# A change to a kernel

A Trainium2 kernel in raw Bass. Each change is traced through the code before it is run; then its result is given, and at the end why.

## The inputs

From the reference program:

~~~python
D_MODEL = 2048
BATCH = 1
SEQ = 256
DEPTH = 2
N_MIXERS = 2
HEAD_DIM = 128
FOX_HEADS = D_MODEL // HEAD_DIM
DIFF_HEADS = D_MODEL // (2 * HEAD_DIM)
D_FF = 256 * ((8 * D_MODEL // 3 + 255) // 256)
CONV_WIDTH = 3
NUM_BUCKETS = 32
MAX_DISTANCE = 128
Q_BLOCK = 128
NORM_EPS = 1e-6
SUBLN_EPS = 1e-5
N_FOX = (DEPTH + 1) // 2
N_DIFF = DEPTH // 2
kernel_name = "hybrid_fox_diffattn_convffn"
_drawn_inputs = setup_inputs
def setup_inputs(seed: int = 0) -> dict:
    key = jax.random.key(seed)
    ks = jax.random.split(key, 20)
    n = jax.random.normal
    D, F = D_MODEL, D_FF
    return {
        "x": n(ks[0], (BATCH, SEQ, D), jnp.float32),
        "attn_norm": 1.0 + 0.02 * n(ks[1], (DEPTH, D), jnp.float32),
        "ffn_norm": 1.0 + 0.02 * n(ks[2], (DEPTH, D), jnp.float32),
        "final_norm": 1.0 + 0.02 * n(ks[3], (D,), jnp.float32),
        "fox_w_in": n(ks[4], (N_FOX, D, 4 * D + FOX_HEADS), jnp.float32) * D ** -0.5,
        "fox_b_f": jax.random.uniform(ks[5], (N_FOX, FOX_HEADS), jnp.float32, 1.0, 4.0),
        "fox_qk_norm": 1.0 + 0.02 * n(ks[6], (N_FOX, 2, HEAD_DIM), jnp.float32),
        "fox_w_out": n(ks[7], (N_FOX, D, D), jnp.float32) * D ** -0.5,
        "diff_w_in": n(ks[8], (N_DIFF, D, 3 * D), jnp.float32) * D ** -0.5,
        "diff_lambda": 0.1 * n(ks[9], (N_DIFF, 4, HEAD_DIM), jnp.float32),
        "diff_subln": 1.0 + 0.02 * n(ks[10], (N_DIFF, 2 * HEAD_DIM), jnp.float32),
        "diff_w_out": n(ks[11], (N_DIFF, D, D), jnp.float32) * D ** -0.5,
        "rel_bias": 0.5 * n(ks[12], (NUM_BUCKETS, DIFF_HEADS, 2), jnp.float32),
        "ffn_w_in": n(ks[13], (DEPTH, D, 2 * F), jnp.float32) * D ** -0.5,
        "ffn_conv_w": n(ks[14], (DEPTH, CONV_WIDTH, F), jnp.float32) * CONV_WIDTH ** -0.5,
        "ffn_conv_b": 0.02 * n(ks[15], (DEPTH, F), jnp.float32),
        "ffn_w_out": n(ks[16], (DEPTH, F, D), jnp.float32) * F ** -0.5,
    }
def setup_inputs(seed=0):
    import zlib
    import numpy as np
    out = dict(_drawn_inputs(seed))
    spreads = {}
    factors = {'attn_norm': 2.865,
     'final_norm': 2.94,
     'fox_qk_norm': 8.0,
     'diff_subln': 5.34,
     'ffn_conv_b': 3.455}
    for name, (base, spread) in spreads.items():
        noise = np.random.default_rng([zlib.crc32(name.encode()), seed]).standard_normal(out[name].shape)
        drawn = base * np.exp(spread * noise) if base else spread * noise
        out[name] = __import__('jax').numpy.asarray(drawn.astype(out[name].dtype))
    for name, factor in factors.items():
        out[name] = (out[name] * factor).astype(out[name].dtype)
    return out
~~~

## The kernel

This version passes the check below. Parts that the changes do not touch are left out, as marked.

~~~python
import math
from contextlib import ExitStack
import numpy as np
import concourse.bass as bass
import concourse.mybir as mybir
F32 = mybir.dt.float32
F32R = mybir.dt.float32r
ALU = mybir.AluOpType
ACT = mybir.ActivationFunctionType
AX = mybir.AxisListType
P = 128
SEQ = 256
TT = SEQ // P
D = 2048
DC = D // P
HEADS = D // P
F = 256 * ((8 * D // 3 + 255) // 256)
FC = F // P
# ... lines 19 to 21 left out
BLOCK = 256
UK = 4
RING = 4
PAIRS = D // BLOCK
D_SIZES = [UK] * (DC // UK)
OUT_UNITS = 12
F_SIZES = [UK] * (FC - 3 * OUT_UNITS) + [UK - 1] * (UK * OUT_UNITS - FC)
UD = len(D_SIZES)
assert sum(F_SIZES) == FC and len(F_SIZES) == OUT_UNITS and UD == RING and OUT_UNITS % RING == 0
SCORES = SEQ + P
# ... lines 32 to 34 left out
SCALE = P ** -0.5
LAMBDA_INIT = 0.8 - 0.6 * math.exp(-0.3 * 1)
LINE = SEQ + P
FFN_BLOCKS = F // BLOCK
FOX_UNITS, DIFF_UNITS, GU_UNITS = 4 * UD, 3 * UD, 2 * UD
U_FOX = 0
U_FOX_OUT = U_FOX + PAIRS * FOX_UNITS
U_GU = [U_FOX_OUT + PAIRS * UD]
U_DOWN = [U_GU[0] + FFN_BLOCKS * GU_UNITS]
U_DIFF = U_DOWN[0] + PAIRS * OUT_UNITS
U_DIFF_OUT = U_DIFF + PAIRS * DIFF_UNITS
U_GU.append(U_DIFF_OUT + PAIRS * UD)
U_DOWN.append(U_GU[1] + FFN_BLOCKS * GU_UNITS)
UNITS = U_DOWN[1] + PAIRS * OUT_UNITS
# ... lines 49 to 54 stand in the diff
FIRST_SPLITS = [1, 3, 4, 5]
VTILES = 1 + 2 * DEPTH
def v_conv(layer, tap):
    return VROWS * (1 + 2 * layer) + FC * tap
# ... lines 59 to 71 left out
def trunk(nc, x, attn_norm, ffn_norm, final_norm, fox_w_in, fox_b_f, fox_qk_norm, fox_w_out, diff_w_in, diff_lambda,
# ... lines 73 to 76 left out
    def sb(name, shape, dtype=F32, at=None):
        size = 4 * int(np.prod(shape[1:]))
        if at is None:
            at = top[0]
            top[0] += (size + 31) // 32 * 32
# ... lines 82 to 93 stand in the diff
    rstd = sb("rstd", [P, SEQ])
    rstd_col = sb("rstd_col", [P, TT])
# ... lines 96 to 99 left out
    mean_sq = sb("mean_sq", [P, 2, SEQ])
    small = sb("small", [P, 32])
# ... lines 102 to 109 stand in the diff
    q_raw = sb("q_raw", [P, 2, SEQ])
    k_raw = sb("k_raw", [P, 2, SEQ])
# ... lines 112 to 114 left out
    gate = sb("gate", [P, 2, SEQ])
# ... lines 116 to 124 left out
    values = sb("values", [P, TT, BLOCK])
    mask = sb("mask", [P, SCORES])
    c_col = sb("c_col", [P, TT, HEADS])
# ... lines 128 to 131 left out
    f_raw = sb("f_raw", [P, DC, HEADS])
    f_work = sb("f_work", [HEADS, 4, SEQ])
    table = sb("table", [BUCKETS + 1, LINE])
    rel = sb("rel", [BUCKETS + 1, HEADS])
# ... lines 136 to 143 stand in the diff
    region_top = max(attention_top, top[0])
    assert region_top <= nc.sbuf_usable_end, (region_top, nc.sbuf_usable_end)
    final_g = sb("final_g", [P, 2, SEQ], at=tokens_at + 4 * DC * SEQ)
    def pb(name, shape):
        return ctx.enter_context(nc.psum_tensor(name, shape, F32))
    acc = [pb("acc_even", [P, 2, 512]), pb("acc_odd", [P, 2, 512])]
# ... lines 150 to 153 left out
    def sem(name):
        return ctx.enter_context(nc.semaphore(name))
    landed = [sem(f"landed{s}") for s in range(RING)]
# ... lines 157 to 162 stand in the diff
    misc_landed = sem("misc_landed")
# ... lines 164 to 198 left out
    line_ready = sem("line_ready")
    line_stored = sem("line_stored")
# ... lines 201 to 229 left out
    g_ready = sem("g_ready")
# ... lines 231 to 234 left out
    up_ready = sem("up_ready")
    product = sem("product")
    hidden_hi_ready = sem("hidden_hi_ready")
    hidden_ready = sem("hidden_ready")
# ... lines 239 to 269 left out
        for layer in range(DEPTH):
# ... lines 271 to 282 left out
    def _(pool):
# ... lines 284 to 289 left out
        pool.memset(heads_hi[:, :, 0:P].bitcast(F32), 0.0).then_inc(f_zero, 1)
        pool.memset(heads_lo[:, :, 0:P].bitcast(F32), 0.0).then_inc(f_zero, 1)
# ... lines 292 to 302 left out
        pool.dma_start(line_dram.ap(), lines[:, :]).then_inc(line_stored, 16)
        pool.wait_ge(line_stored, 16)
# ... lines 305 to 308 left out
    @block.tensor
# ... lines 310 to 325 stand in the diff
            pe.wait_ge(lo_ready, RING + const + 1 + i * stride)
# ... lines 327 to 336 stand in the diff
            for m in range(2):
                mm = pe.matmul(sum_ps[:, 0:SEQ], ones[:, :], square_sum[:, m, :], start=(m == 0), stop=(m == 1))
            mm.then_inc(sums_ready, 1)
        def norm_column(stage):
            pe.wait_ge(rstd_ready, stage + 1)
            for t in range(TT):
                mm = pe.matmul(out_ps[:, t:t + 1], rstd[0:1, t * P:(t + 1) * P], ones[0:1, 0:1], start=True, stop=True)
            mm.then_inc(col_ready, 1)
        pe.wait_ge(x_landed, 16)
        def turn_x(b):
            if b >= 2:
                pe.wait_ge(x_updated, b - 1)
            for m in range(2):
                for t in range(TT):
                    mm = pe.transpose(score_ps[:, b % 2, m * SEQ + t * P:m * SEQ + (t + 1) * P],
                                      x_rows[:, t, (2 * b + m) * P:(2 * b + m + 1) * P], identity[:, :])
            mm.then_inc(x_t, 1)
# ... lines 354 to 371 left out
        def turn_probs(p, n, heads):
# ... lines 373 to 376 left out
            mm.then_inc(probs_turned, 1)
        def attend(p, n, heads):
            pe.wait_ge(probs_t_ready, p + 1 + n)
            for j in range(2):
# ... lines 381 to 383 left out
                mm = pe.matmul(out_ps[:, j * SEQ + P:(j + 1) * SEQ], values[:, 1, j * P:(j + 1) * P],
                               probs_t[:, src, SEQ:SCORES], start=False, stop=True)
            mm.then_inc(attended_ps, 1)
        def fox_pair(i, first):
            u = U_FOX
            if not first:
                fox_scores(i - 1)
            for j in range(UD):
                if first:
                    if j < UD - 1:
                        turn_x(2 * j + 2)
                        turn_x(2 * j + 3)
# ... lines 396 to 402 stand in the diff
                    pe.wait_ge(misc_landed, 48)
# ... lines 404 to 409 left out
                pe.wait_ge(line_ready, 1)
# ... lines 411 to 417 stand in the diff
                    if first:
                        pe.wait_ge(f_lo, 1)
                        pe.wait_ge(rstd_col_ready, 1)
                        for k in range(DC):
                            o = out_ps[:, 0:SEQ]
                            pe.matmul(o, heads_hi[:, k, 0:P], in_hi[:, k, :], start=(k == 0), stop=False)
                            pe.matmul(o, heads_hi[:, k, 0:P], in_lo[:, k, :], start=False, stop=False)
                            mm = pe.matmul(o, heads_lo[:, k, 0:P], in_hi[:, k, :], start=False, stop=(k == DC - 1))
                        mm.then_inc(f_mult, 1)
# ... lines 427 to 435 left out
                    attend(i - 1, 0, 2)
# ... lines 437 to 443 stand in the diff
                    pe.matmul(sum_ps[:, :], ones[:, :], squares[:, :, :].rearrange("p m t -> p (m t)"),
                              start=True, stop=True).then_inc(k_sums, 1)
            for j in range(UD):
                if j == 0:
                    pe.wait_ge(drained, B_FOX + 4 * i + 2)
                unit_tokens(u + 12 + j, i, FOX_UNITS, UK * j, UK, DC - 1, 1)
                if j == 0 and first:
                    pe.wait_ge(f_step, 5)
                    for t in range(TT):
                        mm = pe.transpose(out_ps[:, t * HEADS:(t + 1) * HEADS], f_work[:, 3, t * P:(t + 1) * P],
                                          identity[0:HEADS, 0:HEADS])
                    mm.then_inc(f_t, 1)
# ... lines 456 to 458 left out
        def attention_out(u, blocks_drained, in0, stage, turned, last_pair):
            def two_blocks(i, first):
                for b in range(2):
                    for j in range(UD):
                        if j == 0 and first:
                            pe.wait_ge(drained, blocks_drained)
                        elif j == 0:
                            pe.wait_ge(x_updated, PAIRS * stage + 2 * i + b - 1)
                        if first and b == 0:
# ... lines 468 to 470 left out
                                turn_probs(PAIRS - 1, in0, turned)
# ... lines 472 to 478 stand in the diff
        def fox_last():
# ... lines 480 to 482 left out
        def feed_forward(layer):
            stage = 1 + 2 * layer
            def hidden_block(i, first):
                for g in range(2):
                    for j in range(UD):
                        if j == 0 and first:
                            pe.wait_ge(x_updated, PAIRS * stage + PAIRS - 1 + g)
                        elif j == 0:
# ... lines 491 to 497 stand in the diff
            with pe.Fori(1, FFN_BLOCKS) as i:
                hidden_block(i, False)
            def two_blocks(i, last):
                for b in range(2):
                    k = 0
                    for j, nk in enumerate(F_SIZES):
                        if j == 0 and isinstance(i, int):
                            pe.wait_ge((g_ready, up_ready)[b], FFN_BLOCKS * (layer + 1))
                        elif j == 0:
# ... lines 507 to 514 stand in the diff
                                final_turn(2 * i)
                            elif not isinstance(i, int):
# ... lines 517 to 520 left out
        def final_turn(n):
            pe.wait_ge(final_scaled, n + 1)
            for t in range(TT):
                for m in range(2):
                    mm = pe.transpose(out_ps[:, t * BLOCK + m * P:t * BLOCK + (m + 1) * P],
                                      final_g[:, m, t * P:(t + 1) * P], identity[:, :])
            mm.then_inc(final_t, 1)
        feed_forward(0)
        def diff_scores(p):
            pe.wait_ge(drained, B_DIFF + 3 * p + 2)
            for j in range(2):
                for q, keys, o in ((1, SEQ, 0), (0, P, SEQ)):
                    mm = pe.matmul(score_ps[:, j, o:o + keys], q_raw[:, j, q * P:(q + 1) * P], k_raw[:, j, 0:keys],
                                   start=True, stop=True)
            mm.then_inc(scores_done, 1)
        def subln_sums(p):
            pe.wait_ge(sub_squared, p + 1)
            for m in range(2):
                mm = pe.matmul(sum_ps[:, 0:SEQ], ones[:, :], squares[:, m, :], start=(m == 0), stop=(m == 1))
            mm.then_inc(sub_sums, 1)
        def diff_head(i, first):
            u = U_DIFF
            if not first:
                diff_scores(i - 1)
            for j in range(UD):
                if j == 0 and first:
                    pe.wait_ge(x_updated, PAIRS * 2 + PAIRS - 1)
                elif j == 0:
# ... lines 549 to 555 stand in the diff
                if j == 0 and first:
# ... lines 557 to 563 stand in the diff
                    turn_probs(i - 1, PAIRS, 1)
                if j == 2 and not first:
                    attend(i - 1, PAIRS, 1)
            for j in range(UD):
                if j == 0:
                    pe.wait_ge(drained, B_DIFF + 3 * i + 1)
                unit_tokens(u + 8 + j, i, DIFF_UNITS, UK * j, UK, DC - 1, 0)
# ... lines 571 to 586 left out
    def _(act):
# ... lines 588 to 597 left out
        for layer in range(DEPTH):
            taps = ffn_conv_w[layer].rearrange("w (c p) -> (w c) p", p=P)
            act.dma_start(vector_rows[0:2 * FC, 1 + 2 * layer, :], taps[0:2 * FC, :]).then_inc(rows_landed, 16)
            act.dma_start(vector_rows[0:FC, 2 + 2 * layer, :], taps[2 * FC:3 * FC, :]).then_inc(rows_landed, 16)
# ... lines 602 to 609 left out
        def split(const, i, stride, nk):
            s = const % RING
# ... lines 612 to 617 stand in the diff
            act.activation(log, mean, ACT.Ln).then_inc(sems["log"], 1)
            act.wait_ge(sems["log"], count)
# ... lines 620 to 622 left out
        def norm(stage):
            guess_rstd(token_norm, stage + 1, 1)
        def residual_pair(stage, b, g_column):
            act.wait_ge(x_updated, PAIRS * stage + 1 + b)
            act.wait_ge(sum_updated, (PAIRS + 1) * stage + 1 + b)
            act.activation(squares[:, :, :], residual[:, bass.ds(2 * b, 2), :], ACT.Square).then_inc(squared, 1)
            for m in range(2):
                ins = act.activation(in_hi[:, bass.ds(2 * b + m, 1), :], residual[:, bass.ds(2 * b + m, 1), :],
                                     ACT.Copy, scale=vectors[:, bass.ds(2 * b + (g_column + m), 1)])
            ins.then_inc(in_hi_ready, 1)
# ... lines 633 to 639 left out
        act.activation(small[:, 2:4], acc[1][:, 1, 0:2], ACT.Exp).then_inc(lam_exp, 1)
        act.wait_ge(misc_landed, 48)
        act.wait_ge(f_zero, 2)
        act.activation(heads_hi[:, :, 0:HEADS], f_raw[:, :, :], ACT.Copy).then_inc(f_hi, 1)
        def exponents(p, n):
            act.wait_ge(max_done, p + 1 + n)
            for j in range(2):
                act.activation(expd[:, j, 0:SEQ], logits[:, j, 0:SEQ], ACT.Exp, bias=neg_max[:, j:j + 1],
                               accum_out=exp_sum[:, j:j + 1])
                ins = act.activation(expd[:, j, SEQ:SCORES], logits[:, j, SEQ:SCORES], ACT.Exp,
                                     bias=neg_max[:, 2 + j:3 + j], accum_out=exp_sum[:, 2 + j:3 + j])
            ins.then_inc(exp_done, 1)
        def copy_probs(p, n, heads):
            act.wait_ge(probs_turned, p + 1 + n)
            act.activation(probs_t[:, 0:heads, :], score_ps[:, 0:heads, 0:SCORES], ACT.Copy).then_inc(probs_t_ready, 1)
        def heads_part(p, n):
            act.wait_ge(attended_done, p + 1 + n)
            act.activation(heads_hi[:, bass.ds(2 * p, 2), :], attended[:, :, :], ACT.Copy).then_inc(heads_hi_ready, 1)
# ... lines 658 to 663 stand in the diff
                    exponents(i - 1, 0)
                if j == 4:
                    act.wait_ge(drained, B_FOX + 1 + 4 * i)
                    act.activation(squares[:, :, :], q_raw[:, :, :], ACT.Square).then_inc(q_squared, 1)
# ... lines 668 to 673 left out
                if j == 8:
                    act.wait_ge(drained, B_FOX + 2 + 4 * i)
                    act.activation(squares[:, :, :], k_raw[:, :, :], ACT.Square).then_inc(k_squared, 1)
# ... lines 677 to 714 left out
        def feed_forward(layer):
            stage = 1 + 2 * layer
            n0 = FFN_BLOCKS * layer
# ... lines 718 to 723 stand in the diff
                    if j == 4:
                        act.wait_ge(g_ready, n0 + 1 + i)
                        for m in range(2):
                            ins = act.activation(conv[:, m, :], g_pad[:, m, 0:SEQ], ACT.Copy,
                                                 scale=vectors[:, bass.ds(2 * i + (v_conv(layer, 0) + m), 1)])
                        ins.then_inc(tap0, 1)
                    if j == 6:
                        act.wait_ge(tap2, n0 + 1 + i)
                        for m in range(2):
                            ins = act.activation(conv[:, m, :], conv[:, m, :], ACT.Gelu,
                                                 bias=vectors[:, bass.ds(2 * i + (v_conv(layer, 3) + m), 1)])
                        ins.then_inc(gelu_done, 1)
                act.wait_ge(product, n0 + 1 + i)
                act.activation(hidden_hi[:, bass.ds(2 * i, 2), :], up[:, :, :], ACT.Copy).then_inc(hidden_hi_ready, 1)
            hidden_block(0, True)
            with act.Fori(1, FFN_BLOCKS) as i:
                hidden_block(i, False)
            act.preload_act_table_set("natural_log_exp_and_others")
            def two_blocks(i, last):
                for b in range(2):
                    for j in range(OUT_UNITS):
                        if not (last and b == 1 and j >= OUT_UNITS - RING):
                            split(U_DOWN[layer] + RING + b * OUT_UNITS + j, i, 2 * OUT_UNITS,
                                  F_SIZES[(j + RING) % OUT_UNITS])
                    if layer < DEPTH - 1:
                        residual_pair(stage + 1, 2 * i + b, V_ATTN + DC * (layer + 1))
# ... lines 750 to 758 left out
        def final_pair(n):
# ... lines 760 to 763 left out
            for m in range(2):
                ins = act.activation(final_g[:, m, :], residual[:, bass.ds(2 * n + m, 1), :].rearrange("p a t -> p (a t)"),
                                     ACT.Copy, scale=vectors[:, bass.ds(2 * n + (V_FINAL + m), 1)])
            ins.then_inc(final_scaled, 1)
# ... lines 768 to 772 left out
            guess_rstd(sub_norm_sems, p + 1, 1)
# ... lines 774 to 779 stand in the diff
                    if j == 0:
# ... lines 781 to 811 left out
    def _(dve):
# ... lines 813 to 819 left out
        def two_wide(row):
            return row[:, None, :].to_broadcast((P, 2, SEQ))
        def residual_pair(stage, b, g_column, update):
            update(b).then_inc(x_updated, 1)
            finish_pair(stage, b, g_column)
        def finish_pair(stage, b, g_column):
            n = PAIRS * stage
            dve.wait_ge(squared, n + 1 + b)
            dve.wait_ge(sum_updated, (PAIRS + 1) * stage + 1 + b)
            dve.tensor_tensor(square_sum[:, :, :], square_sum[:, :, :], squares[:, :, :], ALU.add)\
               .then_inc(sum_updated, 1)
            if g_column is None:
# ... lines 832 to 834 left out
            for m in range(2):
                chunk = bass.ds(2 * b + m, 1)
                ins = dve.scalar_tensor_tensor(in_lo[:, chunk, :], residual[:, chunk, :],
# ... lines 838 to 847 stand in the diff
            dve.tensor_scalar(mean_sq[:, 0:wide, :], sums, 1.0 / n, epsilon, ALU.mult, ALU.add)\
               .then_inc(sems["mean"], 1)
        def finish_rstd(sems, count, dst, wide, done):
            sq, mean, first = (t[:, 0:wide, :] for t in (logs, mean_sq, guess))
            dve.wait_ge(sems["guess_sq"], count)
            dve.scalar_tensor_tensor(mean, sq, -0.5, mean, ALU.mult, ALU.mult).then_inc(sems["half"], 1)
            dve.wait_ge(sems["half"], count)
            dve.scalar_tensor_tensor(dst, mean, 1.5, first, ALU.add, ALU.mult).then_inc(done, 1)
            dve.wait_ge(done, count)
        def norm(stage):
            dve.wait_ge(sums_ready, stage + 1)
            dve.memset(square_sum[:, :, :], 0.0).then_inc(sum_updated, 1)
            take_mean(token_norm, 1, D, NORM_EPS)
            finish_rstd(token_norm, stage + 1, rstd[:, None, :], 1, rstd_ready)
# ... lines 862 to 873 stand in the diff
            dve.wait_ge(x_t, b + 1)
# ... lines 875 to 879 left out
        dve.tensor_copy(vectors[:, :], acc[1][:, 0, 0:VTILES * VROWS]).then_inc(vectors_ready, 1)
        dve.wait_ge(vectors_ready, 1)
        lam = vectors[:, V_LAM:V_LAM + 4].rearrange("p (a b) -> p a b", b=2)
        dve.tensor_tensor(small[:, 0:2], lam[:, :, 0], lam[:, :, 1], ALU.mult).then_inc(lam_prod, 1)
        dve.tensor_scalar(scaled[:, 0:1], vectors[:, V_QK:V_QK + 1], SCALE, None, ALU.mult).then_inc(scaled_ready, 1)
# ... lines 885 to 920 left out
        def fox_probs(p):
            inverse(p, 0)
            for j in range(2):
                for t, lo, hi in ((1, 0, SEQ), (0, SEQ, SCORES)):
                    s = j + 2 * (1 - t)
                    ins = dve.tensor_scalar(probs[:, j, lo:hi], expd[:, j, lo:hi], inv_sum[:, s:s + 1], None, ALU.mult)
            ins.then_inc(probs_done, 1)
        def fox_attended(p):
            dve.wait_ge(attended_ps, p + 1)
            dve.wait_ge(gate_ready, p + 1)
            dve.tensor_tensor(attended[:, :, :], out_ps[:, :].rearrange("p (m t) -> p m t", m=2), gate_sig[:, :, :],
                              ALU.mult).then_inc(attended_done, 1)
        def heads_part(p, n):
            dve.wait_ge(heads_hi_ready, p + 1 + n)
            dve.tensor_tensor(heads_lo[:, bass.ds(2 * p, 2), :], attended[:, :, :],
                              heads_hi[:, bass.ds(2 * p, 2), :].bitcast(F32), ALU.subtract).then_inc(heads_ready, 1)
        def fox_pair(i, first):
            if not first:
                fox_logits(i - 1)
            for j in range(FOX_UNITS):
                split(U_FOX + RING + j, i, FOX_UNITS, UK)
                if j == 2 and not first:
                    fox_probs(i - 1)
# ... lines 944 to 950 stand in the diff
                    dve.wait_ge(q_sums, i + 1)
                    take_mean(q_norm_sems, 2, P, NORM_EPS)
                if j == 10:
# ... lines 954 to 960 stand in the diff
                        dve.tensor_tensor(f_work[:, 3, :], out_ps[0:HEADS, 0:SEQ], rstd[0:HEADS, :], ALU.mult)\
                           .then_inc(f_step, 1)
                        dve.wait_ge(f_step, 1)
                        dve.tensor_scalar(f_work[:, 0, :], f_work[:, 3, :], small[0:HEADS, 8:9], None, ALU.add)\
# ... lines 965 to 968 left out
                    dve.scalar_tensor_tensor(q_norm[:, :, :], q_raw[:, :, :], scaled[:, 0:1], head_rstd[:, :, :],
                                             ALU.mult, ALU.mult).then_inc(q_ready, 1)
                if j == 9 and not first:
                    heads_part(i - 1, 0)
                if j == 10 and first:
# ... lines 974 to 979 left out
                    dve.wait_ge(f_step, 4)
# ... lines 981 to 987 stand in the diff
                if j == 12 and first:
                    dve.wait_ge(f_step, 5)
                    dve.scalar_tensor_tensor(
                        neg_c[:, :, :], f_work[:, 3, :][:, None, :].to_broadcast((HEADS, HEADS, SEQ)), -1.0,
                        identity[0:HEADS, 0:HEADS][:, :, None].to_broadcast((HEADS, HEADS, SEQ)),
                        ALU.mult, ALU.mult).then_inc(c_ready, 1)
                if j == 13:
                    if first:
                        dve.wait_ge(f_t, 1)
                        dve.tensor_copy(c_col[:, :, :], out_ps[:, 0:TT * HEADS].rearrange("p (t h) -> p t h", t=TT))\
                           .then_inc(c_ready, 1)
                    dve.wait_ge(gate_exped, i + 1)
                    dve.tensor_scalar(gate_exp[:, :, :], gate_exp[:, :, :], 1.0, None, ALU.add).then_inc(gate_step, 1)
# ... lines 1001 to 1007 stand in the diff
        def attention_out(u, stage, g_column, first_extra):
            def two_blocks(i, first):
                if first:
                    first_extra(None)
                for b in range(2):
                    for j in range(UD):
                        split(u + RING + b * UD + j, i, 2 * UD, UK)
# ... lines 1015 to 1021 stand in the diff
        def fox_last(j):
            if j is None:
# ... lines 1024 to 1030 left out
        def feed_forward(layer):
            stage = 1 + 2 * layer
            n0 = FFN_BLOCKS * layer
            dve.wait_ge(line_stored, 16)
            dve.memset(g_pad[:, :, 0:2], 0.0).then_inc(pad_zero, 1)
            def hidden_block(i, first):
                for j in range(GU_UNITS):
                    split(U_GU[layer] + RING + j, i, GU_UNITS, UK)
# ... lines 1039 to 1045 stand in the diff
                            for m in range(2):
                                ins = dve.scalar_tensor_tensor(
                                    conv[:, m, :], g_pad[:, m, tap:tap + SEQ],
                                    vectors[:, bass.ds(2 * i + (v_conv(layer, tap) + m), 1)], conv[:, m, :],
                                    ALU.mult, ALU.add)
                            ins.then_inc(done, 1)
# ... lines 1052 to 1058 stand in the diff
                dve.wait_ge(hidden_hi_ready, n0 + 1 + i)
                dve.tensor_tensor(hidden_lo[:, bass.ds(2 * i, 2), :], up[:, :, :],
                                  hidden_hi[:, bass.ds(2 * i, 2), :].bitcast(F32), ALU.subtract)\
                   .then_inc(hidden_ready, 1)
            hidden_block(0, True)
            with dve.Fori(1, FFN_BLOCKS) as i:
                hidden_block(i, False)
            def two_blocks(i, last):
                for b in range(2):
                    for j in range(OUT_UNITS):
                        if not (last and b == 1 and j >= OUT_UNITS - RING):
                            split(U_DOWN[layer] + RING + b * OUT_UNITS + j, i, 2 * OUT_UNITS,
                                  F_SIZES[(j + RING) % OUT_UNITS])
                        if layer == DEPTH - 1 and j == 4:
                            if b == 1:
                                final_copy(2 * i)
                            elif not (isinstance(i, int) and i == 0):
# ... lines 1076 to 1082 stand in the diff
                    two_blocks(i, False)
            else:
# ... lines 1085 to 1087 left out
        def final_copy(n):
            dve.wait_ge(final_t, n + 1)
            dve.tensor_copy(token_major[:, :, bass.ds(n * BLOCK, BLOCK)],
                            out_ps[:, :].rearrange("p (t c) -> p t c", t=TT)).then_inc(final_copied, 1)
        feed_forward(0)
        def diff_logits(p):
            dve.wait_ge(scores_done, PAIRS + 1 + p)
            dve.wait_ge(bias_landed, 16 + 16 * p)
            for j in range(2):
                for lo, hi in ((0, SEQ), (SEQ, SCORES)):
                    ins = dve.scalar_tensor_tensor(logits[:, j, lo:hi], score_ps[:, j, lo:hi], SCALE,
                                                   bias_tile[:, j, hi - lo - 1::-1], ALU.mult, ALU.add)
            ins.then_inc(logits_done, 1)
            maxima(p, PAIRS)
        def diff_probs(p):
# ... lines 1103 to 1113 left out
            ins.then_inc(probs_done, 1)
# ... lines 1115 to 1120 left out
        def diff_subln(p):
            finish_rstd(sub_norm_sems, p + 1, head_rstd[:, 0:1, :], 1, sub_rstd)
            for m in range(2):
                ins = dve.scalar_tensor_tensor(attended[:, m, :], attended[:, m, :], scaled[:, 1 + m:2 + m],
                                               head_rstd[:, 0, :], ALU.mult, ALU.mult)
            ins.then_inc(attended_done, 1)
        def diff_head(i, first):
            if not first:
                diff_logits(i - 1)
# ... lines 1130 to 1136 stand in the diff
                        diff_probs(i - 1)
                    if j == 7:
                        diff_copy(i - 1)
                    if j == 10:
                        diff_mean(i - 1)
# ... lines 1142 to 1152 stand in the diff
        diff_head(0, True)
        with dve.Fori(1, PAIRS) as i:
# ... lines 1155 to 1177 left out
def kernel(**inputs):
# ... lines 1179 to 1182 left out
    for name in _INS + ["buckets"]:
        a = bucket_table() if name == "buckets" else np.ascontiguousarray(inputs[name])
        arrays[f"in_{name}_dram"] = a
        args.append(nc.dram_tensor(f"in_{name}_dram", a.shape, mybir.dt.from_np(a.dtype), kind="ExternalInput").ap())
    args.append(nc.dram_tensor("out_0_dram", (1, SEQ, D), F32, kind="ExternalOutput").ap())
# ... lines 1188 to 1190 left out
~~~

## The check

Each version is built for the chip and then run in the instruction-level simulator with its race detector on. The run must end, and the outputs must be finite and agree with the reference within bounds. A version can fail by a data race, a semaphore race, a deadlock, NaN or inf, wrong values, a read of memory that it has not written, or a refusal by the build. The simulator fills memory that was never written with NaN and refuses most reads of bytes that still belong to an earlier tile. The race detector takes semaphore waits and drains, with what follows from them, as order. Queue order serves between TensorE's matmuls and transposes, except in the row-tile case below; on another engine it does not order a compute instruction's write after an earlier compute instruction's read, whatever the distance. It also counts as data races, when nothing orders them, two engines on one PSUM bank and 32-partition quadrant, reads included; two matmuls from different row tiles of one tiling mode into one bank and quadrant; and two Pool instructions in which different Q7 cores both read or both write the same 16 partitions, the cores being counted from each operand's start partition. A wait on an engine's compute instruction covers its earlier compute instructions. Most reads of SBUF or PSUM bytes last written under another tensor's name are refused, padding included.

## Change 1, to the kernel above

~~~diff
--- before.py
+++ after.py
@@ -49,6 +49,10 @@
 B_FOX = 0
 B_DIFF = B_FOX + 4 * PAIRS
 B_ALL = B_DIFF + 3 * PAIRS
+X_FOX = 0
+X_GU = [X_FOX + 3 * PAIRS]
+X_DIFF = X_GU[0] + 2 * FFN_BLOCKS
+X_GU.append(X_DIFF + 2 * PAIRS)
 V_ATTN, V_FFN, V_FINAL, V_QK, V_SUBLN, V_LAM = 0, 2 * DC, 4 * DC, 5 * DC, 5 * DC + 2, 5 * DC + 4
 VROWS = V_LAM + 4
 assert 2 * FC == VROWS
@@ -82,12 +86,12 @@
         return nc.alloc_sbuf_tensor_at(name, shape, dtype, offset=at)
     residual = sb("residual", [P, DC, SEQ])
     tokens_at = top[0]
-    in_hi = sb("in_hi", [P, DC, SEQ], F32R)
-    in_lo = sb("in_lo", [P, DC, SEQ], F32R)
+    in_hl = sb("in_hl", [P, DC, 2, SEQ], F32R)
     token_major = sb("token_major", [P, TT, D], at=tokens_at)
     raw = sb("raw", [P, RING, UK, BLOCK])
-    w_hi = sb("w_hi", [P, RING, UK, BLOCK], F32R)
-    w_lo = sb("w_lo", [P, RING, UK, BLOCK], F32R)
+    w_hl = sb("w_hl", [P, RING, UK, 2, BLOCK], F32R)
+    in_hi, in_lo = in_hl[:, :, 0, :], in_hl[:, :, 1, :]
+    w_hi, w_lo = w_hl[:, :, :, 0, :], w_hl[:, :, :, 1, :]
     vectors = sb("vectors", [P, VTILES * VROWS])
     identity = sb("identity", [P, P])
     ones = sb("ones", [P, P])
@@ -102,8 +106,8 @@
     scaled = sb("scaled", [P, 4])
     bias_tile = sb("bias_tile", [P, 2, SEQ])
     region = top[0]
-    heads_hi = sb("heads_hi", [P, DC, SEQ], F32R)
-    heads_lo = sb("heads_lo", [P, DC, SEQ], F32R)
+    heads_hl = sb("heads_hl", [P, DC, 2, SEQ], F32R)
+    heads_hi, heads_lo = heads_hl[:, :, 0, :], heads_hl[:, :, 1, :]
     rows16_at = top[0]
     x_rows = sb("x_rows", [P, TT, D])
     neg_c = sb("neg_c", [HEADS, HEADS, SEQ], at=rows16_at)
@@ -136,8 +140,8 @@
     lines = sb("lines", [HEADS, LINE])
     attention_top = top[0]
     top[0] = region
-    hidden_hi = sb("hidden_hi", [P, FC, SEQ], F32R)
-    hidden_lo = sb("hidden_lo", [P, FC, SEQ], F32R)
+    hidden_hl = sb("hidden_hl", [P, FC, 2, SEQ], F32R)
+    hidden_hi, hidden_lo = hidden_hl[:, :, 0, :], hidden_hl[:, :, 1, :]
     g_pad = sb("g_pad", [P, 2, SEQ + 2])
     conv = sb("conv", [P, 2, SEQ])
     up = sb("up", [P, 2, SEQ])
@@ -157,6 +161,10 @@
     hi_ready = sem("hi_ready")
     lo_ready = sem("lo_ready")
     multiplied = sem("multiplied")
+    cross_ready = sem("cross_ready")
+    summed = sem("summed")
+    half_added = sem("half_added")
+    values_half = sem("values_half")
     drained = sem("drained")
     rows_landed = sem("rows_landed")
     x_landed = sem("x_landed")
@@ -310,16 +318,16 @@
     def _(pe):
         pe.sem_inc(multiplied, RING)
         pe.wait_ge(const_ready, 3)
-        def unit_features(const, i, stride, k0, nk, last_k, x_hi, x_lo, bank):
+        def unit_features(const, i, stride, k0, nk, last_k, x_hl, bank):
             s = const % RING
             pe.wait_ge(lo_ready, RING + const + 1 + i * stride)
             for m in range(2):
                 for kk in range(nk):
                     k, c = k0 + kk, slice(m * P, (m + 1) * P)
-                    o = acc[bank][:, m, 0:SEQ]
-                    pe.matmul(o, w_hi[:, s, kk, c], x_hi[:, k, :], start=(k == 0), stop=False)
-                    pe.matmul(o, w_hi[:, s, kk, c], x_lo[:, k, :], start=False, stop=False)
-                    mm = pe.matmul(o, w_lo[:, s, kk, c], x_hi[:, k, :], start=False, stop=(k == last_k))
+                    pe.matmul(acc[bank][:, m, :], w_hi[:, s, kk, c], x_hl[:, k, :, :].rearrange("p a t -> p (a t)"),
+                              start=(k == 0), stop=False, skip_group_check=True)
+                    mm = pe.matmul(acc[bank][:, m, SEQ:2 * SEQ], w_lo[:, s, kk, c], x_hl[:, k, 0, :],
+                                   start=False, stop=(k == last_k), skip_group_check=True)
             mm.then_inc(multiplied, 1)
         def unit_tokens(const, i, stride, k0, nk, last_k, bank):
             s = const % RING
@@ -327,10 +335,10 @@
             for t in range(TT):
                 for kk in range(nk):
                     k, c = k0 + kk, slice(t * P, (t + 1) * P)
-                    o = acc[bank][:, t, 0:BLOCK]
-                    pe.matmul(o, in_hi[:, k, c], w_hi[:, s, kk, :], start=(k == 0), stop=False)
-                    pe.matmul(o, in_hi[:, k, c], w_lo[:, s, kk, :], start=False, stop=False)
-                    mm = pe.matmul(o, in_lo[:, k, c], w_hi[:, s, kk, :], start=False, stop=(k == last_k))
+                    pe.matmul(acc[bank][:, t, :], in_hi[:, k, c], w_hl[:, s, kk, :, :].rearrange("p a n -> p (a n)"),
+                              start=(k == 0), stop=False, skip_group_check=True)
+                    mm = pe.matmul(acc[bank][:, t, BLOCK:2 * BLOCK], in_lo[:, k, c], w_hi[:, s, kk, :],
+                                   start=False, stop=(k == last_k), skip_group_check=True)
             mm.then_inc(multiplied, 1)
         def norm_sums(stage):
             pe.wait_ge(sum_updated, (PAIRS + 1) * (stage + 1))
@@ -396,7 +404,7 @@
                     pe.wait_ge(in_ready, 2 * j + 2)
                 elif j == 0:
                     pe.wait_ge(drained, B_FOX + 4 * i - 1)
-                unit_features(u + j, i, FOX_UNITS, UK * j, UK, DC - 1, in_hi, in_lo, 0)
+                unit_features(u + j, i, FOX_UNITS, UK * j, UK, DC - 1, in_hl, 0)
                 if first and j == 1:
                     pe.wait_ge(lam_prod, 1)
                     pe.matmul(acc[1][:, 1, 0:2], ones[:, :], small[:, 0:2], start=True, stop=True).then_inc(lam_sum, 1)
@@ -411,7 +419,7 @@
             for j in range(UD):
                 if j == 0 and not first:
                     pe.wait_ge(drained, B_FOX + 4 * i)
-                unit_features(u + 4 + j, i, FOX_UNITS, UK * j, UK, DC - 1, in_hi, in_lo, 1)
+                unit_features(u + 4 + j, i, FOX_UNITS, UK * j, UK, DC - 1, in_hl, 1)
                 if j == 0 and first:
                     norm_column(0)
                 if j == (1 if first else 0):
@@ -437,7 +445,7 @@
             for j in range(UD):
                 if j == 0:
                     pe.wait_ge(drained, B_FOX + 4 * i + 1)
-                unit_features(u + 8 + j, i, FOX_UNITS, UK * j, UK, DC - 1, in_hi, in_lo, 0)
+                unit_features(u + 8 + j, i, FOX_UNITS, UK * j, UK, DC - 1, in_hl, 0)
                 if j == 1:
                     pe.wait_ge(k_squared, i + 1)
                     pe.wait_ge(q_norm_sems["mean"], i + 1)
@@ -472,7 +480,7 @@
                             if j == UD - 1:
                                 last_pair()
                                 pe.wait_ge(heads_ready, in0 + PAIRS)
-                        unit_features(u + b * UD + j, i, 2 * UD, UK * j, UK, DC - 1, heads_hi, heads_lo, b)
+                        unit_features(u + b * UD + j, i, 2 * UD, UK * j, UK, DC - 1, heads_hl, b)
             two_blocks(0, True)
             with pe.Fori(1, PAIRS // 2) as i:
                 two_blocks(i, False)
@@ -491,7 +499,7 @@
                             pe.wait_ge((g_ready, up_ready)[g], FFN_BLOCKS * layer + i)
                         if first and g == 0:
                             pe.wait_ge(in_ready, PAIRS * stage + 2 * j + 2)
-                        unit_features(U_GU[layer] + g * UD + j, i, GU_UNITS, UK * j, UK, DC - 1, in_hi, in_lo, g)
+                        unit_features(U_GU[layer] + g * UD + j, i, GU_UNITS, UK * j, UK, DC - 1, in_hl, g)
                     if first and g == 0:
                         norm_sums(stage)
             hidden_block(0, True)
@@ -507,8 +515,8 @@
                             pe.wait_ge(x_updated, PAIRS * (stage + 1) + 2 * i + b - 1)
                         if b == 0 and isinstance(i, int):
                             pe.wait_ge(hidden_ready, FFN_BLOCKS * layer + (k + nk + 1) // 2)
-                        unit_features(U_DOWN[layer] + b * OUT_UNITS + j, i, 2 * OUT_UNITS, k, nk, FC - 1, hidden_hi,
-                                      hidden_lo, b)
+                        unit_features(U_DOWN[layer] + b * OUT_UNITS + j, i, 2 * OUT_UNITS, k, nk, FC - 1, hidden_hl,
+                                      b)
                         k += nk
                         if layer == DEPTH - 1 and j == 3:
                             if b == 1:
@@ -549,7 +557,7 @@
                     pe.wait_ge(drained, B_DIFF + 3 * i)
                 if first:
                     pe.wait_ge(in_ready, PAIRS * 2 + 2 * j + 2)
-                unit_features(u + j, i, DIFF_UNITS, UK * j, UK, DC - 1, in_hi, in_lo, 0)
+                unit_features(u + j, i, DIFF_UNITS, UK * j, UK, DC - 1, in_hl, 0)
             if first:
                 norm_sums(2)
             for j in range(UD):
@@ -557,7 +565,7 @@
                     pe.wait_ge(x_updated, PAIRS * 2 + PAIRS)
                 elif j == 0:
                     pe.wait_ge(drained, B_DIFF + 3 * i - 1)
-                unit_features(u + 4 + j, i, DIFF_UNITS, UK * j, UK, DC - 1, in_hi, in_lo, 1)
+                unit_features(u + 4 + j, i, DIFF_UNITS, UK * j, UK, DC - 1, in_hl, 1)
                 if j == 0 and first:
                     norm_column(2)
                 if j == 0 and not first:
@@ -612,6 +620,9 @@
             act.wait_ge(landed[s], 16 * (const // RING + 1) + i * (16 * stride // RING))
             act.wait_ge(multiplied, const + 1 + i * stride)
             act.activation(w_hi[:, s, 0:nk, :], raw[:, s, 0:nk, :], ACT.Copy).then_inc(hi_ready, 1)
+        def copy_cross(const, i, stride, units_done, dst, bank):
+            act.wait_ge(multiplied, units_done)
+            act.activation(dst, acc[bank][:, :, SEQ:2 * SEQ], ACT.Copy).then_inc(cross_ready, 1)
         def guess_rstd(sems, count, wide):
             log, first, mean = (t[:, 0:wide, :] for t in (logs, guess, mean_sq))
             act.wait_ge(sems["mean"], count)
@@ -658,6 +669,10 @@
         def fox_pair(i, first):
             for j in range(FOX_UNITS):
                 split(U_FOX + RING + j, i, FOX_UNITS, UK)
+                if j in (3, 7, 11):
+                    n = j // UD
+                    copy_cross(X_FOX + n, i, 3, RING + U_FOX + j + 1 + i * FOX_UNITS,
+                               (q_raw, k_raw, gate)[n][:, :, :], n % 2)
                 if first and j == 3:
                     norm(0)
                 if j == 0 and not first:
@@ -718,6 +733,14 @@
             def hidden_block(i, first):
                 for j in range(GU_UNITS):
                     split(U_GU[layer] + RING + j, i, GU_UNITS, UK)
+                    if j == 3:
+                        copy_cross(X_GU[layer], i, 2, RING + U_GU[layer] + UD + i * GU_UNITS,
+                                   g_pad[:, :, 2:2 + SEQ], 0)
+                    if j == 7:
+                        if not first:
+                            act.wait_ge(hidden_ready, n0 + i)
+                        copy_cross(X_GU[layer] + 1, i, 2, RING + U_GU[layer] + 2 * UD + i * GU_UNITS,
+                                   up[:, :, :], 1)
                     if first and j == 3:
                         norm(stage)
                         act.preload_act_table_set("gelu_and_others")
@@ -774,6 +797,9 @@
         def diff_head(i, first):
             for j in range(DIFF_UNITS):
                 split(U_DIFF + RING + j, i, DIFF_UNITS, UK)
+                if j in (3, 7):
+                    n = j // UD
+                    copy_cross(X_DIFF + n, i, 2, RING + U_DIFF + j + 1 + i * DIFF_UNITS, (q_raw, k_raw)[n][:, :, :], n)
                 if first and j == 3:
                     norm(2)
                 if not first:
@@ -838,10 +864,12 @@
                                                vectors[:, bass.ds(2 * b + (g_column + m), 1)],
                                                in_hi[:, chunk, :].bitcast(F32), ALU.mult, ALU.subtract)
             ins.then_inc(in_ready, 1)
-        def add_block(bank):
+        def add_block(bank, stage):
             def update(b):
                 pair = residual[:, bass.ds(2 * b, 2), :]
-                return dve.tensor_tensor(pair, pair, acc[bank][:, :, 0:SEQ], ALU.add)
+                dve.tensor_tensor(pair, pair, acc[bank][:, :, 0:SEQ], ALU.add).then_inc(half_added, 1)
+                dve.wait_ge(half_added, PAIRS * (stage - 1) + 1 + b)
+                return dve.tensor_tensor(pair, pair, acc[bank][:, :, SEQ:2 * SEQ], ALU.add)
             return update
         def take_mean(sems, wide, n, epsilon):
             sums = sum_ps[:, 0:wide * SEQ].rearrange("p (m t) -> p m t", m=wide)
@@ -862,12 +890,20 @@
         def norm_column(n):
             dve.wait_ge(col_ready, n)
             dve.tensor_copy(rstd_col[:, :], out_ps[:, 0:TT]).then_inc(rstd_col_ready, 1)
-        def scale_block(dst, bank):
-            return dve.tensor_tensor(dst, acc[bank][:, :, 0:SEQ], two_wide(rstd), ALU.mult)
-        def drain_values(bank, column_count):
+        def scale_block(const, i, stride, dst, bank):
+            dve.wait_ge(cross_ready, const + 1 + i * stride)
+            dve.tensor_tensor(dst, acc[bank][:, :, 0:SEQ], dst, ALU.add).then_inc(summed, 1)
+            dve.wait_ge(summed, const + 1 + i * stride)
+            return dve.tensor_tensor(dst, dst, two_wide(rstd), ALU.mult)
+        def drain_values(p, n, bank, column_count):
             dve.wait_ge(rstd_col_ready, column_count)
             for t in range(TT):
                 ins = dve.tensor_scalar(values[:, t, :], acc[bank][:, t, 0:BLOCK], rstd_col[:, t:t + 1], None, ALU.mult)
+            ins.then_inc(values_half, 1)
+            dve.wait_ge(values_half, p + 1 + n)
+            for t in range(TT):
+                ins = dve.scalar_tensor_tensor(values[:, t, :], acc[bank][:, t, BLOCK:2 * BLOCK],
+                                               rstd_col[:, t:t + 1], values[:, t, :], ALU.mult, ALU.add)
             ins.then_inc(drained, 1)
         dve.memset(square_sum[:, :, :], 0.0).then_inc(sum_updated, 1)
         def take_x(b):
@@ -944,7 +980,7 @@
                 if j == 3:
                     if first:
                         norm(0)
-                    scale_block(q_raw[:, :, :], 0).then_inc(drained, 1)
+                    scale_block(X_FOX, i, 3, q_raw[:, :, :], 0).then_inc(drained, 1)
                 if j == 4 and first:
                     norm_column(1)
                 if j == 6:
@@ -954,7 +990,7 @@
                     dve.wait_ge(k_sums, i + 1)
                     take_mean(k_norm_sems, 2, P, NORM_EPS)
                 if j == 7:
-                    scale_block(k_raw[:, :, :], 1).then_inc(drained, 1)
+                    scale_block(X_FOX + 1, i, 3, k_raw[:, :, :], 1).then_inc(drained, 1)
                 if j == 8:
                     if first:
                         dve.wait_ge(f_mult, 1)
@@ -981,7 +1017,7 @@
                     dve.tensor_tensor_scan(f_work[:, 3, :], f_work[:, 0, :], f_work[:, 2, :], 0.0, ALU.mult, ALU.add)\
                        .then_inc(f_step, 1)
                 if j == 11:
-                    scale_block(gate[:, :, :], 0).then_inc(drained, 1)
+                    scale_block(X_FOX + 2, i, 3, gate[:, :, :], 0).then_inc(drained, 1)
                     finish_rstd(k_norm_sems, i + 1, head_rstd[:, :, :], 2, k_rstd)
                     dve.scalar_tensor_tensor(k_norm[:, :, :], k_raw[:, :, :], vectors[:, V_QK + 1:V_QK + 2],
                                              head_rstd[:, :, :], ALU.mult, ALU.mult).then_inc(k_ready, 1)
@@ -1001,7 +1037,7 @@
                     dve.wait_ge(gate_step, i + 1)
                     dve.reciprocal(gate_sig[:, :, :], gate_exp[:, :, :]).then_inc(gate_ready, 1)
                 if j == 15:
-                    drain_values(1, 1)
+                    drain_values(i, 0, 1, 1)
         fox_pair(0, True)
         with dve.Fori(1, PAIRS) as i:
             fox_pair(i, False)
@@ -1015,7 +1051,7 @@
                         if first and b == 0:
                             first_extra(j)
                     dve.wait_ge(multiplied, RING + u + (b + 1) * UD + i * (2 * UD))
-                    residual_pair(stage, 2 * i + b, g_column, add_block(b))
+                    residual_pair(stage, 2 * i + b, g_column, add_block(b, stage))
             two_blocks(0, True)
             with dve.Fori(1, PAIRS // 2) as i:
                 two_blocks(i, False)
@@ -1039,7 +1075,7 @@
                     if j == 3:
                         if first:
                             norm(stage)
-                        scale_block(g_pad[:, :, 2:2 + SEQ], 0).then_inc(g_ready, 1)
+                        scale_block(X_GU[layer], i, 2, g_pad[:, :, 2:2 + SEQ], 0).then_inc(g_ready, 1)
                     if j == 5:
                         dve.wait_ge(tap0, n0 + 1 + i)
                         for tap, done in ((1, tap1), (2, tap2)):
@@ -1052,7 +1088,7 @@
                             if tap == 1:
                                 dve.wait_ge(tap1, n0 + 1 + i)
                     if j == 7:
-                        scale_block(up[:, :, :], 1).then_inc(up_ready, 1)
+                        scale_block(X_GU[layer] + 1, i, 2, up[:, :, :], 1).then_inc(up_ready, 1)
                         dve.wait_ge(gelu_done, n0 + 1 + i)
                         dve.wait_ge(up_ready, n0 + 1 + i)
                         dve.tensor_tensor(up[:, :, :], up[:, :, :], conv[:, :, :], ALU.mult).then_inc(product, 1)
@@ -1076,7 +1112,7 @@
                                 final_copy(2 * i - 1)
                     dve.wait_ge(multiplied, RING + U_DOWN[layer] + (b + 1) * OUT_UNITS + i * (2 * OUT_UNITS))
                     g_column = V_ATTN + DC * (layer + 1) if layer < DEPTH - 1 else None
-                    residual_pair(stage + 1, 2 * i + b, g_column, add_block(b))
+                    residual_pair(stage + 1, 2 * i + b, g_column, add_block(b, stage + 1))
             two_blocks(0, False)
             if layer < DEPTH - 1:
                 with dve.Fori(1, PAIRS // 2) as i:
@@ -1130,7 +1166,7 @@
             for j in range(DIFF_UNITS):
                 if j == 11:
                     dve.wait_ge(multiplied, RING + U_DIFF + DIFF_UNITS + DIFF_UNITS * i)
-                    drain_values(0, 2)
+                    drain_values(i, PAIRS, 0, 2)
                 split(U_DIFF + RING + j, i, DIFF_UNITS, UK)
                 if not first:
                     if j == 1:
@@ -1142,11 +1178,11 @@
                 if j == 3:
                     if first:
                         norm(2)
-                    scale_block(q_raw[:, :, :], 0).then_inc(drained, 1)
+                    scale_block(X_DIFF, i, 2, q_raw[:, :, :], 0).then_inc(drained, 1)
                 if j == 4 and first:
                     norm_column(2)
                 if j == 7:
-                    scale_block(k_raw[:, :, :], 1).then_inc(drained, 1)
+                    scale_block(X_DIFF + 1, i, 2, k_raw[:, :, :], 1).then_inc(drained, 1)
                 if j == 11 and not first:
                     diff_subln(i - 1)
                     heads_part(i - 1, PAIRS)
~~~

### Trace

1. Hunks in diff order.
- X_FOX, X_GU and X_DIFF are bases for counts on `cross_ready` and `summed`.
- `in_hl`, `w_hl`, `heads_hl` and `hidden_hl` interleave the hi and lo halves; the old names become views.
- Four semaphores are new: `cross_ready`, `summed`, `half_added`, `values_half`.
- `unit_features` and `unit_tokens` issue one 512-wide matmul plus one 256-wide matmul into columns 256:512 of a bank of `acc`. The calls pass the pair.
- ACT gains `copy_cross` into q_raw, k_raw, gate, g_pad and up.
- DVE: `add_block` becomes two adds, `scale_block` becomes add then scale, `drain_values` becomes two passes. The calls pass counts.

2. Matmul shape. `acc[bank][:, m, :]` is 512 fp32, which is 2 KiB or one bank. The Trainium skill allows 512 moving columns and 512 output columns. `x_hl[:, k, :, :]` is 2 x 256 contiguous elements, so the rearrange is legal. Do stale bits spoil the cross half? `start=(k == 0)` clears the whole bank and writes all 512 columns; the 256-wide product then finds its bits set and adds. Each m has its own bank. Columns 0:256 give hi·hi and columns 256:512 give the two cross terms: the same three products as before.

3. Space. Each merged tensor has its parts' total: 32 KiB for `in_hl`, 90112 bytes for `hidden_hl` (F = 5632, FC = 44). Later offsets stay. `token_major` (16 KiB) and `final_g` still lie inside the input pair, which is dead by then.

4. Counts. FFN_BLOCKS = 22, so X_GU[0] = 24, X_DIFF = 68, X_GU[1] = 84. Fox trip 0 waits for 1, 2, 3, trip 3 for 10, 11, 12, trip 7 for 22, 23, 24. FFN layer 0 waits for 25 to 68, diff 69 to 84, layer 1 from 85. ACT makes one increment per call in that order, so no wait is early or starved. `half_added` uses `PAIRS * (stage - 1) + 1 + b`: stages 1 to 4 give 1 to 32. `values_half` gives 1 to 8, then 9 to 16.

5. Banks. ACT reads `acc` after `multiplied`; q trip 0 waits for RING + 4 = 8, which is unit 3 done. DVE reads the same bank after `cross_ready`. PE rewrites it after `drained`, `g_ready` or `up_ready`, each now on the scale after `act.wait_ge` and `summed`. Output blocks wait for `x_updated`, on the second add. No two engines share a bank unordered.

6. Is ACT's write of q_raw ordered after the earlier trip's readers? Queue order does not serve there. PE's first unit waits for `drained` at `B_FOX + 4 * i - 1`, the gate drain at j = 11, after q_norm was made. Unit 3's `multiplied` carries that. For k_raw the wait is 4i, the values drain at j = 15, after k_norm at j = 11. The gate reader is followed by `gate_exped`, which DVE awaits at j = 13 before that drain. In diff, `diff_scores(i - 1)` precedes the units on PE, and `multiplied` covers it.

7. g_pad between FFN trips: could ACT at j = 3 overwrite columns that the taps of trip i-1 still read? Unit 3 of trip i uses the split made at j = 7 of trip i-1, issued by DVE after the j = 5 taps. Its `lo_ready` covers those taps, and DVE had waited for `tap0`, so ACT's own read is covered too. `up` has `act.wait_ge(hidden_ready, n0 + i)`, which comes after hidden_lo, itself after hidden_hi.

8. g_pad in the first trip of layer 0. Its bytes belong to the attention region: `top[0] = region`, so it starts at region + 90112 and takes 2064 bytes. DVE guards this with `dve.wait_ge(line_stored, 16)` before its first write, `dve.memset(g_pad[:, :, 0:2], 0.0)`. The guarded reader is `pool.dma_start(line_dram.ap(), lines[:, :])`. Formerly all g_pad writes stood behind that wait. Now ACT makes the first write of columns 2:258, with only `multiplied` at RING + U_GU[0] + 4.

9. Does `multiplied` carry `line_stored`? Units 0 to 3 of the gate block use weights split during `attention_out`, since splits run RING = 4 ahead; those DVE instructions precede the wait. PE also needs `x_updated` and `in_ready`, both from the end of `attention_out`, again before it. `line_ready` orders only the filling of lines, not the DMA's read. The write of `up` is different: unit 4 needs a split made after the wait, so that write is covered.

10. Does lines overlap g_pad? Printed sizes before it: heads 32768, x_rows 16384, q_raw, k_raw and gate 6144, values 2048, mask 1536, c_col 128, f_raw 1024, f_work 4096, table 1536, rel 64: 65728 bytes. The definitions of q_norm, k_norm, head_rstd, gate_exp, gate_sig, logits, expd, probs, probs_t and attended are left out. Their used shapes suggest 3 x 2048 + 2 x 2048 + 4 x 3072 + 2048 = 24576, putting lines near 90304 to 91840, plus some small columns. That would lie inside g_pad's 90112 to 92176. The exact offset cannot be formed, and an omitted tensor of about 2 KiB could move lines into conv, which is safe.

11. Remaining operands. In `scale_block` and `drain_values` each DVE instruction has one PSUM tensor. The in-place second passes wait for `summed`, `half_added` or `values_half`. ACT's Copy needs no particular table set. ACT reaches `copy_cross` before `norm`, and DVE's norm does not wait for `cross_ready`, so no cycle forms.

12. The counts, banks and arithmetic hold. The weak place is ACT's first g_pad write in layer 0, which has left the shelter of `line_stored`. The storing DMA's read of lines is ordered with it by no printed line. If the offsets fall as estimated, a data race is reported first. The open offset leaves a substantial chance of passing.

Verdict before the run: it fails with a data race (chance of passing: 40 in 100).

### Result

The version failed with a data race.

~~~text
RaceCondition: Single-core race (core 0)
WRITE(g_pad_97) without proper synchronization with prior op READ(lines_95) that updates line_stored to 16, but this WRITE only waited on line_stored >= 0. The prior op is SDMA packets on SWDGE queue 0 (qPoolDynamic) engines 0,1,2,3,4,5,6,7,8,9,10,11,12,13,14,15 (#0 on engine 0).
Prior Instruction I-843 :  PL DMACopy wait:S[line_ready]>=1 out=[dt.float32@line_dram_set:[[384, 16], [1, 384]]] in=[dt.float32@lines_95_set:[[384, 16], [1, 384]]] queue=qPoolDynamic mode=Copy oob_is_err=True cce_op=AluOpType.bypass single_packet=False ant_dge_precooked=False  update:S[line_stored]+=16
Current Instruction I-5621 : ACT Activation wait:S[multiplied]>=168 out=[dt.float32@g_pad_97_set+2:[[516, 128], [258, 2], [1, 256]]] in=[dt.float32@acc_even_set+256:[[1024, 128], [512, 2], [1, 256]], 0, 1, 0] func=ActivationFunctionType.Copy  update:S[cross_ready]++1
~~~

## Trying a fix

Steps 8 to 12 found this fault: I-5621 is ACT's `copy_cross` into `g_pad[:, :, 2:2 + SEQ]`, behind `multiplied` at 168 alone. I-843 is the DMA reading `lines`. The repair must put `line_stored` at 16 before that first write.

~~~diff
--- before.py
+++ after.py
@@ -735,4 +735,6 @@
                     split(U_GU[layer] + RING + j, i, GU_UNITS, UK)
                     if j == 3:
+                        if first:
+                            act.wait_ge(line_stored, 16)
                         copy_cross(X_GU[layer], i, 2, RING + U_GU[layer] + UD + i * GU_UNITS,
                                    g_pad[:, :, 2:2 + SEQ], 0)
~~~

The DMA itself raises `line_stored` to 16, so ACT's copy now follows its read of `lines`; later trips follow that wait. The write of `up` was already covered through DVE's wait and unit 4's split. DVE and Pool already wait for the same count, so no new deadlock is expected. The remaining risk is a fault in the FFN, differential or final part, which the first run never reached. Chance of passing: 86 in 100.

The patched version passed the check.

The run confirms that the patched version passes the simulator's check; it was not run on a chip. The patch cures the fault and keeps the whole change. It gives up only ACT's freedom to copy before the store has finished; in layer 1 the count is already there. The forecast's "which the first run never reached" is false of the FFN: the reported write belongs to that part's first trip.

## Why change 1 failed

The deciding rule, from the check's statement, is that semaphore waits and what follows from them make order. Before the change every g_pad write sat on DVE behind `dve.wait_ge(line_stored, 16)`, so none could meet the store's read. The Trainium skill says that all of a DMA's data has landed only at the full count of 16, so the missing order is real on a chip as well. The store is issued far earlier, though, and whether it could still be reading then was not run.

The trace in hindsight. The verdict before the run was right. Steps 8 and 9 decided it: the write left the shelter of `line_stored`, and its wait on `multiplied`, 4 + 160 + 4, needs from DVE only instructions that stand before DVE's wait.

One sentence of step 5 is inexact, without effect on the verdict: the scale in `scale_block` stands behind DVE's own waits on `cross_ready` and `summed`, and the `drained` of the values blocks is on the second pass of `drain_values`, not on a scale. Step 11 is inexact too, again without effect: the scale in `scale_block` reads no PSUM tensor, so its DVE instructions have at most one each, which is what the rule asks. Recounted, from `region`: g_pad starts at 44 x 2 x 256 x 4 = 90112 bytes and ends at 92176; the printed attention sizes sum to 65728; the fox waits 10, 11, 12 in trip 3 and layer 1's start at 85 hold.

Step 10 rested on left-out definitions: its 24576 bytes, and so `lines` near 90304, were a guess. The message settles the doubt about the overlap, though not the exact offset. The patched version's pass also fits steps 4 to 7 and 11, which found no second fault; that covers the simulator only.

To carry over. When a change gives another engine the first write of a buffer that reuses bytes, list the waits that guarded the old writer's first write, and check that the new writer's own waits, with what follows from them, order it after every access that those waits guarded against, a DMA still reading the old bytes included.
